# A change to a kernel

A Trainium2 kernel in raw Bass. Each change is traced through the code before it is run; then its result is given, and at the end why.

## The inputs

From the reference program:

~~~python
D_MODEL = 1024
BATCH = 1
SEQ = 1024
DEPTH = 1
CHUNK = 64
RET_HEADS = 8
RET_DQK = 64
RET_DV = 128
SB_HEADS = 8
SB_DH = 64
SB_BLOCK = 128
D_FF = 4 * D_MODEL
ROPE_BASE = 10000.0
EPS = 1e-6
RET_QK = RET_HEADS * RET_DQK
RET_V = RET_HEADS * RET_DV
SB_W = SB_HEADS * SB_DH
IN_SPLITS = (RET_QK, RET_QK, RET_V, RET_V, SB_W, SB_W, SB_W, D_MODEL, D_MODEL)
D_IN = 2 * RET_QK + 2 * RET_V + 3 * SB_W + 2 * D_MODEL
kernel_name = "hybrid_retention_stickbreaking_block"
_drawn_inputs = setup_inputs
def setup_inputs(seed: int = 0) -> dict:
    key = jax.random.key(seed)
    ks = jax.random.split(key, 18)
    nrm = jax.random.normal
    f32 = jnp.float32
    x = nrm(ks[0], (BATCH, SEQ, D_MODEL), f32)
    c = nrm(ks[1], (BATCH, D_MODEL), f32)
    offset = jax.random.randint(ks[2], (BATCH, 1), 0, 256, dtype=jnp.int32) * CHUNK
    positions = (offset + jnp.arange(SEQ, dtype=jnp.int32)[None, :]).astype(jnp.int32)
    ada_w = nrm(ks[3], (DEPTH, D_MODEL, 6 * D_MODEL), f32) * D_MODEL ** -0.5
    ada_b = 0.01 * nrm(ks[4], (DEPTH, 6 * D_MODEL), f32)
    pre_mix_g = 1.0 + 0.02 * nrm(ks[5], (DEPTH, D_MODEL), f32)
    post_mix_g = 1.0 + 0.02 * nrm(ks[6], (DEPTH, D_MODEL), f32)
    pre_ffn_g = 1.0 + 0.02 * nrm(ks[7], (DEPTH, D_MODEL), f32)
    post_ffn_g = 1.0 + 0.02 * nrm(ks[8], (DEPTH, D_MODEL), f32)
    w_in = nrm(ks[9], (DEPTH, D_MODEL, D_IN), f32) * D_MODEL ** -0.5
    ret_gn_g = 1.0 + 0.02 * nrm(ks[10], (DEPTH, RET_V), f32)
    w_ret_branch = nrm(ks[11], (DEPTH, RET_V, D_MODEL), f32) * RET_V ** -0.5
    w_sb_branch = nrm(ks[12], (DEPTH, SB_W, D_MODEL), f32) * SB_W ** -0.5
    w_out = nrm(ks[13], (DEPTH, D_MODEL, D_MODEL), f32) * D_MODEL ** -0.5
    w_ff1 = nrm(ks[14], (DEPTH, D_MODEL, D_FF), f32) * D_MODEL ** -0.5
    w_ff2 = nrm(ks[15], (DEPTH, D_FF, D_MODEL), f32) * D_FF ** -0.5
    return {"x": x, "c": c, "positions": positions, "ada_w": ada_w, "ada_b": ada_b,
            "pre_mix_g": pre_mix_g, "post_mix_g": post_mix_g, "pre_ffn_g": pre_ffn_g,
            "post_ffn_g": post_ffn_g, "w_in": w_in, "ret_gn_g": ret_gn_g,
            "w_ret_branch": w_ret_branch, "w_sb_branch": w_sb_branch, "w_out": w_out,
            "w_ff1": w_ff1, "w_ff2": w_ff2}
def setup_inputs(seed=0):
    import zlib
    import numpy as np
    out = dict(_drawn_inputs(seed))
    spreads = {}
    factors = {'ada_b': 3.199,
     'pre_mix_g': 3.441,
     'post_mix_g': 4.805,
     'pre_ffn_g': 53.121,
     'post_ffn_g': 81.11,
     'ret_gn_g': 60.729}
    for name, (base, spread) in spreads.items():
        noise = np.random.default_rng([zlib.crc32(name.encode()), seed]).standard_normal(out[name].shape)
        drawn = base * np.exp(spread * noise) if base else spread * noise
        out[name] = __import__('jax').numpy.asarray(drawn.astype(out[name].dtype))
    for name, factor in factors.items():
        out[name] = (out[name] * factor).astype(out[name].dtype)
    return out
~~~

## The kernel

This version passes the check below. Parts that the changes do not touch are left out, as marked.

~~~python
import math
from contextlib import ExitStack
import numpy as np
import concourse.bass as bass
from concourse import mybir
P = 128
D = 1024
S = 1024
T = S // P
KC = D // P
HALF = 512
CHUNK = 64
# ... lines 13 to 19 left out
GATE_G, GATE_TILES = 2, 16
RET_G, RET_TILES = 4, 18
# ... lines 22 to 27 left out
PC_GATE = PC_STICK + 3 * STICK_G
PC_MERGE = PC_GATE + 3 * GATE_G
PC_OUT = PC_MERGE + MERGE_G
# ... lines 31 to 49 left out
ADA_V = 8
# ... lines 51 to 59 left out
MIX = [(c, slice(0, S)) for c in (4, 5, 6, 7, 0, 1)] + [(c, slice(th * HALF, (th + 1) * HALF)) for th in range(2) for c in (2, 3)]
UNITS = tuple(u for i in range(T) for u in ([(i, 0, i + 1, True)] if i < 4 else [(i, i - 3, i + 1, True), (i, 0, i - 3, False)]))
N_UNITS = len(UNITS)
ALL_UNITS = 4 * N_UNITS
FIRST_UNIT = tuple(k for k, u in enumerate(UNITS) if u[3])
LAST_UNIT = tuple(k for k, u in enumerate(UNITS) if u[1] == 0)
STICK_TILE = ([("q", 0, 0), ("k", 0, 0)] +
              [("v", 0, t) for t in range(4)] + [("q", 0, 1), ("k", 0, 1), ("v", 0, 4), ("v", 0, 5), ("q", 1, 0), ("v", 0, 6), ("k", 1, 0), ("v", 0, 7)] +
              [("q", 1, 1), ("k", 1, 1), ("q", 2, 0), ("k", 2, 0)] + [("v", 1, t) for t in range(4)] +
              [("q", 2, 1), ("k", 2, 1), ("v", 1, 4), ("v", 1, 5), ("q", 3, 0), ("v", 1, 6), ("k", 3, 0), ("v", 1, 7)] +
              [("q", 3, 1), ("k", 3, 1)] + [("a", 0, j) for j in range(4)])
TILE_AT = {t: n for n, t in enumerate(STICK_TILE)}
SLOT_FREE = {TILE_AT["k", 0, 1]: 2, TILE_AT["v", 0, 7]: 3, TILE_AT["k", 1, 1]: 4, TILE_AT["k", 2, 1]: 5, TILE_AT["v", 1, 7]: 6, TILE_AT["k", 3, 1]: 7}
LOW_AFTER = tuple(sum(t[0] in "qk" for t in STICK_TILE[:n]) for n in range(len(STICK_TILE) + 1))
STICK_BESIDE = {
    0: ((2, 0, 8), (3, 0, 8)), 1: ((4, 0, 8), (5, 0, 8)), 2: ((6, 0, 8),), 3: ((7, 0, 8), (8, 0, 8)), 4: ((9, 0, 8),),
    5: ((10, 0, 4),), 6: ((10, 4, 8),), 7: ((11, 0, 8),), 8: ((12, 0, 4),), 9: ((12, 4, 8),), 10: ((13, 0, 8),),
    12: ((14, 0, 5),), 13: ((14, 5, 8), (15, 0, 3)), 14: ((15, 3, 8),), 15: ((16, 0, 4),), 16: ((16, 4, 8),), 17: ((17, 0, 4),),
    18: ((17, 4, 8),), 19: ((18, 0, 8),), 20: ((19, 0, 8),), 21: ((20, 0, 8),), 22: ((21, 0, 8),),
    24: ((22, 0, 5),), 25: ((22, 5, 8), (23, 0, 3)), 26: ((23, 3, 8),), 27: ((24, 0, 8),), 28: ((25, 0, 8),), 29: ((26, 0, 4),),
    30: ((26, 4, 8),), 31: ((27, 0, 8),), 32: ((28, 0, 4),), 33: ((28, 4, 8),), 34: ((29, 0, 8),),
# ... lines 81 to 88 stand in the diff
P1, P4, P6, P5, P7, P3, P2 = range(7)
P_FSLOT = (0, 1, 2, 0, 1, 2, 0)
P_WSLOT = (0, 1, 2, 3, 0, 1, 2)
H_ORDER = ((0, 0), (0, 1), (1, 0), (1, 1), (2, 0), (2, 1), (3, 1), (3, 0))
H_TOKENS = tuple((c, th) for th in range(2) for c in range(4))
C_FREE = (28 - FF_TILES, 32 - FF_TILES, 0, 24 - FF_TILES)
W_FREE = (2, 4, 6, 8, 12, 16, 20)
W_FREE_TOKENS = (5, 6, 7, 8, 12, 16, 20)
F_FREE = (0, 28 - FF_TILES, 32 - FF_TILES, 12, 16, 20, 24)
E_P1, E_P4, E_P6, E_P5, E_P7, E_P3, E_P2 = 0, 4, 8, 12, 16, 24, 28
FF_PLAIN = 2
Q1, Q2, Q6, Q7, Q5, Q4, Q3 = range(7)
O_R11, O_R12, O_S2, O_S3, O_S1, O_R22, O_S4 = range(7)
Q_WSLOT = (0, 1, 2, 3, 0, 1, 2)
Q_RING = (0, 1, 2, 0, 1, 2, 0)
P_WSLOT_W = (3, 0, 1, 2, 3, 0, 2)
F_FREE_W = (8, 0, 4, 12, 16, 20, 24)
W_UNITS, W_TILES, W_COPIES, W_ADDS, FF2_TILES = 14, 14, 6, 8, 28
TL_W = TL_FF + FF_PLAIN * FF_TILES
LAST_T = (4, 5, 6, 7, 0, 1, 2, 3)
SUM_SLOT = tuple((p + 1) % 3 for p in range(8))
# ... lines 110 to 133 left out
A_RAW, A_SUM, A_PHI, A_WHI, A_WLO = (2 * RET_G, 5 * RET_G), 4 * RET_G, 2 * RET_G, 7 * RET_G, 9 * RET_G
# ... lines 135 to 143 left out
        self.eng, self.sem, self.n, self.add = eng, sem, 0, None
# ... lines 145 to 149 left out
        self.add, self.first, self.per = it * per, self.n, per
    def leave(self, turns):
        assert self.n - self.first == self.per, (self.n - self.first, self.per)
        self.n, self.add = self.first + turns * self.per, None
def build_block(nc, x, wstream, ada, ada_rows, smalls, pos, ident, maskd, dprime, adab, postg, out, m1_dram, mods, x2_dram, ops, aops):
# ... lines 155 to 158 left out
    with ctx:
# ... lines 160 to 178 left out
        with ExitStack() as c:
            a_hi = sb("a_hi", [P, KC, S], f32r, c)
            a_lo = sb("a_lo", [P, KC, S], f32r, c)
# ... lines 182 to 184 left out
        with ExitStack() as c:
            ada_s = sb("ada_s", [P, 2 * ADA_V + 4, D], f32, c)
# ... lines 187 to 266 left out
        def sum_parts(k, n):
            slot, cols = SUM_SLOT[2 * k + n // 2], slice(n % 2 * HALF, (n % 2 + 1) * HALF)
            return f_hi[:, slot, n % 2, :], f_lo[:, slot, n % 2, :], fs_f[:, 3 + slot, cols]
# ... lines 270 to 283 left out
        ps = ctx.enter_context(nc.psum_tensor("ps", [P, 8, HALF], f32))
# ... lines 285 to 289 left out
        def chunk_bank(u):
            return ps[:, 2 + u % 4 if u < 8 else 4 + (u - 8) % 3, :]
        def ada_at(n):
            return n if n < ADA_V else n + 4
# ... lines 294 to 310 left out
        w_split, stick_whi, out_whi = sem("w_split"), sem("stick_whi"), sem("out_whi")
        gemm_done = sem("gemm_done")
        ev_act, ev_dve = sem("ev_act"), sem("ev_dve")
        ada_sum, n1_sc = sem("ada_sum"), sem("n1_sc")
        ada_acc, ada_row_in = sem("ada_acc"), [sem(f"ada_row_in{n}") for n in range(ADA_RING)]
        ada_mm, ada_ev, mods_out = sem("ada_mm"), sem("ada_ev"), sem("mods_out")
        act_own, dve_own = sem("act_own"), sem("dve_own")
        ang_ready, trig_done = sem("ang_ready"), sem("trig_done")
        n1_root, n1_x, n1_tr, n1_split = sem("n1_root"), sem("n1_x"), sem("n1_tr"), sem("n1_split")
        ada_in = [sem(f"ada_in{n}") for n in range(ADA_V + 1)]
# ... lines 321 to 326 left out
        as_val, as_hi, as_out = sem("as_val"), sem("as_hi"), sem("as_out")
        ret_raw, rr_in = [sem("ret_raw0"), sem("ret_raw1")], [sem("rr_in_x"), sem("rr_in_a"), sem("rr_in_b")]
        ret_val, r_wsum, r_wph, r_whi, r_wlo, rot_part = sem("ret_val"), sem("r_wsum"), sem("r_wph"), sem("r_whi"), sem("r_wlo"), sem("rot_part")
# ... lines 330 to 350 left out
        def _(sp):
# ... lines 352 to 366 left out
            for n in range(ADA_V - 1):
                ada_load(n, 2 * n, 2 * n + 2)
            for n in range(ADA_V - 1, ADA_V + 1):
                ada_load(n, n + 7, n + 8)
            def piece_in(n):
                for h in range(2):
                    load(wstream[2 * n + h, :, :], h, (w_split, 4 * n + 2 * h - 2))
# ... lines 374 to 403 left out
            ret_load(0, 0, B12, w_split, 4 * PC_MERGE - 2)
            ret_load(1, 0, B11, w_split, 4 * PC_MERGE)
            ada_rows_in(26, 32)
            ret_load(1, 0, B22, r_wlo, 1)
# ... lines 408 to 411 left out
            for g in range(RET_G):
                tl = TL_RET + RET_TILES * g
                if g:
                    ret_load(1, g, B22, r_wlo, 9 * g + 1)
# ... lines 416 to 419 left out
                ret_load(0, g, BGA, r_wlo, 9 * g + 5)
# ... lines 421 to 424 left out
                ret_load(1, g, BGB, r_wlo, 9 * g + 7)
                if g + 1 < RET_G:
                    ret_load(0, g + 1, B12, r_wlo, 9 * g + 8)
# ... lines 428 to 430 left out
                    ret_load(1, g + 1, B11, r_wlo, 9 * g + 9)
# ... lines 432 to 439 left out
            def a_sums(o, slot, *after):
                sp.wait_ge(*after)
                for part, a in enumerate((a_hi, a_lo)):
                    dst = extra[:, part, :, :] if slot == 0 else a[:, 4:8, 0:HALF]
                    sp.dma_start(dst.bitcast(f32), aops[o, :, part, :, :]).then_inc(rr_in[slot], 16)
            sp.wait_ge(r_wlo, 9 * RET_G)
# ... lines 446 to 465 left out
            sp.wait_ge(r_wlo, A_WLO + 14)
            with sp.Fori(PC_MERGE, PC_FF) as n:
                for slot in range(2):
                    load(wstream[ds(2 * n + slot, 1), :, :].rearrange("a p n -> (a p) n"), slot,
                         (w_split, 4 * n + 2 * slot - 2))
# ... lines 471 to 475 left out
            for c in range(2):
                load(unit(0, c), c, (w_split, 4 * PC_FF - 2 + 2 * c))
# ... lines 478 to 550 left out
        def _(pool):
            def piece(n, use, slot, free):
                if free is not None:
                    pool.wait_ge(gemm_done, free)
                for h in range(2):
                    part = slice(h * RAW, (h + 1) * RAW)
                    pool.wait_ge(raw_full[h], 16 * use)
                    nc.gpsimd.tensor_tensor(w_hi[:, slot, part], raw[:, h, :], zero[:, 0:1].broadcast_to([P, RAW]), ALU.add).then_inc(w_split, 1)
                    pool.wait_ge(w_split, 4 * n + 2 * h + 1)
                    nc.gpsimd.tensor_tensor(w_lo[:, slot, part], raw[:, h, :], w_hi[:, slot, part].bitcast(f32),
                                            ALU.subtract).then_inc(w_split, 1)
            nc.gpsimd.memset(zero[:, :], 0.0).then_inc(zero_set, 1)
            pool.wait_ge(zero_set, 1)
            for n in range(PC_GATE + 2):
                for h in range(2):
                    part = slice(h * RAW, (h + 1) * RAW)
                    pool.wait_ge(stick_whi, 2 * n + h + 1)
                    if n == 1 and h == 0:
                        pool.wait_ge(ada_ev, 4)
                    nc.gpsimd.tensor_tensor(w_lo[:, n % 2, part], raw[:, h, :], w_hi[:, n % 2, part].bitcast(f32),
                                            ALU.subtract).then_inc(w_split, 2)
# ... lines 572 to 578 left out
            def ret_low(slot, src, *ready):
                if ready:
                    pool.wait_ge(*ready)
                nc.gpsimd.tensor_tensor(w_lo4[:, slot, :], src, w_hi4[:, slot, :].bitcast(f32), ALU.subtract).then_inc(r_wlo, 1)
# ... lines 583 to 620 left out
            def a_low(n, h, value):
                slot = a_slot(n, h)
                nc.gpsimd.tensor_tensor(w_lo4[:, slot, :], value, w_hi4[:, slot, :].bitcast(f32), ALU.subtract).then_inc(r_wlo, 1)
# ... lines 624 to 633 left out
            for i in range(MERGE_G):
                if i < 2:
                    pool.wait_ge(ar_mm, 24 + 4 * i)
                piece(PC_MERGE + i, RAW_MERGE // 2 + i + 1, i % 2, None if i < 2 else TL_MERGE + MERGE_TILES * (i - 1))
            for j in range(5):
                piece(PC_OUT + j, RAW_OUT // 2 + j + 1, j % 2, TL_OUT + OUT_TILES * (j - 1))
            for j in range(5, OUT_G):
                for h in range(2):
                    part = slice(h * RAW, (h + 1) * RAW)
                    pool.wait_ge(out_whi, 2 * (j - 5) + h + 1)
                    nc.gpsimd.tensor_tensor(w_lo[:, j % 2, part], raw[:, h, :], w_hi[:, j % 2, part].bitcast(f32),
                                            ALU.subtract).then_inc(w_split, 2)
# ... lines 646 to 767 left out
        def _(pe):
# ... lines 769 to 777 left out
            def piece_T(n, slot, xh, xl, free, bank=lambda j: pg[:, j % 4, :], chunks=KC, cols=256, order=TT, after=None):
                pe.wait_ge(w_split, 4 * n + 4)
                for j, (m, th) in enumerate(order):
                    if free(j) is not None:
                        pe.wait_ge(*free(j))
                    tile(bank(j),
                         lambda k: tuple(w[:, slot, k * cols + m * P:k * cols + (m + 1) * P] for w in (w_hi, w_lo)),
# ... lines 785 to 788 left out
            def piece_N(n, slot, xh, xl, free, chunks=KC, cols=256, after=None, tiles=range(T), bank=lambda t: pg[:, t % 4, 0:256], ready=None):
                pe.wait_ge(w_split, 4 * n + 4)
                for t in tiles:
                    if free(t) is not None:
                        pe.wait_ge(*free(t))
                    tile(bank(t),
                         lambda k: (xh[:, k, t * P:(t + 1) * P], xl[:, k, t * P:(t + 1) * P]),
                         lambda k: tuple(w[:, slot, k * cols:(k + 1) * cols] for w in (w_hi, w_lo)),
# ... lines 797 to 802 left out
            def x_transposed(u):
# ... lines 804 to 806 left out
                if 4 <= u < KC:
                    pe.wait_ge(n1_split, 2 * (u - 3))
                if u >= 11:
                    pe.wait_ge(n1_split, 2 * (u - 2))
                for q in range(4):
                    last = nc.tensor.transpose(chunk_bank(u)[:, q * P:(q + 1) * P],
                                               x_slot(4 * th + q)[:, c * P:(c + 1) * P], id_f[:, :])
                last.then_inc(n1_tr, 1)
            def ada_columns(v, rows_, vector, start, stop):
                for c in range(KC):
                    at = KC * (c // 4) + 4 * v + c % 4
                    last = nc.tensor.matmul(ps[:, 7, at:at + 1], rows_[:, c * P:(c + 1) * P], vector,
                                            start=(start and c == 0), stop=stop, skip_group_check=True)
                return last
            def ada_slice(n):
                v, k = divmod(n, ADA_V)
                if n == 2:
                    pe.wait_ge(c_ready, 2)
                pe.wait_ge(ada_in[n // 2 if n < 15 else 8], 16)
                return ada_columns(v, ada_s[:, ada_at(n), :], silu_c[:, k:k + 1], n == 2, False)
            def ada_summed(v):
                pe.wait_ge(ada_sum, ADA_SUMS[v])
                return ada_columns(v, sg[:, v, :, :].rearrange("p h n -> p (h n)"), ones[:, 0:1], False, True)
            def keep_busy(n):
                for q in range(n):
                    nc.tensor.transpose(ps[:, 6, q % 4 * P:(q % 4 + 1) * P], x_slot(q % 4)[:, 0:P], id_f[:, :])
# ... lines 833 to 841 stand in the diff
                return nc.tensor.matmul(outp, lo, r_hi_, start=False, stop=stop, skip_group_check=skip)
            def scores(U):
                G, k = divmod(U, N_UNITS)
                i, b0, b1, diagonal = UNITS[k]
                w = (b1 - b0) * P
                if k in (0, 4):
                    pe.wait_ge(qk_low, LOW_AFTER[TILE_AT["k", G, k // 4] + 1])
                if U:
                    pe.wait_ge(sg_done, 4 * U - 2)
                hi, lo = qk_hi[G % 2], qk_lo[G % 2]
                for n, (a, b) in enumerate(((hi, hi), (lo, hi), (hi, lo))):
                    for h in range(2):
                        rows_ = slice(64 * h, 64 * h + 64)
                        last = nc.tensor.matmul(z_bank(2 * U + h, w), a[rows_, 0, i * P:(i + 1) * P], b[rows_, 1, b0 * P:b1 * P],
                                                start=(n == 0), stop=(n == 2 and not diagonal))
                        if n == 2 and not diagonal:
                            last.then_inc(z_done, 1)
                if diagonal:
                    for h in range(2):
                        nc.tensor.matmul(z_bank(2 * U + h, w)[:, w - P:w], id_b[:, :], msk_b[:, :], start=False, stop=True).then_inc(z_done, 1)
# ... lines 862 to 891 left out
            def stick_tile(n, k0=0, k1=KC):
# ... lines 893 to 895 left out
                if k0 == 0:
                    pe.wait_ge(w_split, 4 * piece + 4)
                    if n >= 4:
                        pe.wait_ge(*((ev_act, EA_STICK + n - 1) if STICK_TILE[n - 2][0] in "va" else (qk_low, LOW_AFTER[n - 1])))
                for k in range(k0, k1):
                    if kind == "v":
                        l, r_ = ((a[:, k, tok * P:(tok + 1) * P] for a in (a_hi, a_lo)), (w[:, slot, k * 256:(k + 1) * 256] for w in (w_hi, w_lo)))
                    else:
                        m, th = ("qk".index(kind), tok) if kind in "qk" else TT[tok]
                        l, r_ = ((w[:, slot, k * 256 + m * P:k * 256 + (m + 1) * P] for w in (w_hi, w_lo)),
                                 (a[:, k, th * HALF:(th + 1) * HALF] for a in (a_hi, a_lo)))
                    last = passes(tile_bank(n)[:, 0:256 if kind == "v" else HALF], *l, *r_, k == 0, k == KC - 1)
                if k1 == KC:
                    last.then_inc(gemm_done, 1)
            def gate_tile(j):
                m, th = TT[j]
                pe.wait_ge(w_split, 4 * (PC_GATE + 1) + 4)
                if j < 3:
                    pe.wait_ge(sg_done, 4 * ALL_UNITS - 4 + 2 * j)
                else:
                    pe.wait_ge(ev_act, EA_GATE + 3)
                tile(pg[:, j, :], lambda k: tuple(w[:, 1, k * 256 + m * P:k * 256 + (m + 1) * P] for w in (w_hi, w_lo)),
# ... lines 918 to 925 stand in the diff
                stick_tile(0, k, k + 1)
                stick_tile(1, k, k + 1)
                if k < 4:
                    x_transposed(4 + k)
            for u in CHUNKS_AFTER[1]:
                x_transposed(u)
            for U in range(ALL_UNITS + 2):
                if U == 2:
                    pe.wait_ge(n1_split, 32)
                if U >= 2:
                    weights_transposed(U - 2)
                if U < ALL_UNITS:
                    scores(U)
                for n, k0, k1 in STICK_BESIDE.get(U, ()):
                    stick_tile(n, k0, k1)
                    for u in CHUNKS_AFTER.get(n, ()):
                        x_transposed(u)
                if U >= ALL_UNITS - 1:
                    gate_tile(U - ALL_UNITS + 1)
                if U >= 2:
                    times_v(U - 2)
            def ada_row(v):
                pe.wait_ge(ada_acc, 8 * v + 8)
                if v == 3:
                    pe.wait_ge(ada_ev, 4 + 2 * v)
# ... lines 951 to 953 left out
            for g in range(GATE_G):
                ea, ev = EA_GATE + 8 * g, EV_GATE + 8 * g
                n = PC_GATE + 3 * g
                if g:
                    piece_T(n, g % 2, a_hi, a_lo, lambda j: (ev_dve, ev - 3 + j))
                    ada_row(1)
                    piece_T(n + 1, 1 - g % 2, a_hi, a_lo, lambda j: (ev_act, ea + j + 1))
# ... lines 961 to 964 left out
                piece_T(n + 2, g % 2, sbt_hi, sbt_lo, lambda j: (ev_act, ea + j + 5) if j < 4 else (ev_dve, ev + j - 3),
                        chunks=4, cols=HALF, order=tuple((m, th) for m in range(4) for th in range(2)))
                ada_row(3 * g)
            def ret_group(g):
# ... lines 969 to 979 left out
                def ret_product(n):
                    part, o, slot, bank, start = RET_PROD[n]
                    slot = RET_SLOT[g][slot]
                    pe.wait_ge(r_wlo, 9 * g + n + 1)
# ... lines 984 to 987 left out
                    for t in range(4):
                        if t % 2 == 0 and bank_free(n, t // 2) is not None:
                            pe.wait_ge(*bank_free(n, t // 2))
                        for k in range(4):
                            if o is not None:
                                cols = slice(k * HALF + t * P, k * HALF + (t + 1) * P)
                                left = (sum_hi[:, cols], sum_lo[:, cols])
                            else:
                                cols = slice(part[1] * HALF + t * P, part[1] * HALF + (t + 1) * P)
                                left = tuple(a[:, part[0] + k, cols] for a in (a_hi, a_lo))
# ... lines 998 to 1001 left out
                        if g:
                            for u in {(0, 1): (0, 1), (0, 3): (2,), (1, 1): (3,)}.get((n, t), ()):
# ... lines 1004 to 1014 left out
                def g_steps(lo, hi):
                    for step in range(lo, hi):
                        (m, th), k = TT[step // KC], step % KC
                        out_ = pg[:, step // KC, :]
                        (wh, wl), (xh, xl) = ((a[:, RET_SLOT[g][k // 4 * 3], k % 4 * 256 + m * P:k % 4 * 256 + (m + 1) * P] for a in (w_hi4, w_lo4)),
                                              (a[:, k, th * HALF:(th + 1) * HALF] for a in (a_hi, a_lo)))
                        if step in (0, 4):
                            pe.wait_ge(r_wlo, 9 * g + 8 + step // 4)
# ... lines 1023 to 1070 left out
            def a_operand(n, k):
                if n in (A_P6, A_P5):
                    return tuple(extra[:, part, k, :] for part in range(2))
                c, th = {A_P1: (0, 0), A_P4: (4, 1)}.get(n, (4, 0))
                return tuple(a[:, c + k, th * HALF:(th + 1) * HALF] for a in (a_hi, a_lo))
# ... lines 1076 to 1081 left out
            for n in range(7):
# ... lines 1083 to 1087 left out
                for m in range(4):
                    h, out_ = m // 2, ps[:, A_BANKS[n][m], :]
                    if m % 2 == 0:
                        pe.wait_ge(r_wlo, A_WLO + 2 * n + h + 1)
# ... lines 1092 to 1097 left out
                    for u in {(A_P1, 0): (0, 1), (A_P1, 2): (2,), (A_P1, 3): (3,)}.get((n, m), ()):
                        r_transposed(RET_G - 1, u)
            pe.wait_ge(r_lo_done, 4 * RET_G)
            for i in range(MERGE_G):
                piece_T(PC_MERGE + i, i % 2, r_hi, r_lo,
# ... lines 1103 to 1113 left out
            for p in range(OUT_G):
# ... lines 1115 to 1121 left out
                piece_N(PC_OUT + p, p % 2, a_hi, a_lo,
# ... lines 1123 to 1236 left out
        def _(act):
# ... lines 1238 to 1243 left out
            def piece_high(n, h):
                act.wait_ge(raw_full[h], 16 * (n + 1))
                nc.scalar.activation(w_hi[:, n % 2, h * RAW:(h + 1) * RAW], raw[:, h, :], ACT.Copy).then_inc(stick_whi, 1)
            piece_high(0, 0)
            piece_high(0, 1)
            def square_x(i):
                if i in (0, 2) or i >= 4:
                    act.wait_ge(x_rows_in[i // 2 if i < 4 else i - 2], 16)
                own(nc.scalar.activation(sq[:, :], x_slot(i), ACT.Square, scale=D ** -0.5, accum_out=tiny[:, i:i + 1]))
            def root_x(th):
                nc.scalar.activation(tiny[:, 16 + 4 * th:20 + 4 * th], tiny[:, 4 * th:4 * th + 4], ACT.Sqrt,
                                     bias=tiny[:, 91:92]).then_inc(n1_root, 1)
            def scale_x(u):
                c = u % KC
                act.wait_ge(n1_tr, u + 1)
                nc.scalar.activation(chunk_bank(u), chunk_bank(u), ACT.Identity, bias=shift1[:, c:c + 1],
                                     scale=scale1[:, c:c + 1]).then_inc(n1_sc, 1)
            for i in range(4):
                square_x(i)
            root_x(0)
            act.wait_ge(n1_recip, 1)
            for i in range(4):
                nc.scalar.activation(x_slot(i), x_slot(i), ACT.Copy, scale=tiny[:, 24 + i:25 + i]).then_inc(n1_x, 1)
            act.wait_ge(ang_ready, 2)
            nc.scalar.activation(sinT[:, :, :], ang[:, :, :], ACT.Sin).then_inc(trig_done, 1)
            nc.scalar.activation(cosT[:, :, :], angk[:, :, :], ACT.Sin, bias=tiny[:, 90:91], scale=-1.0).then_inc(trig_done, 1)
# ... lines 1270 to 1281 stand in the diff
                bank = tile_bank(n)
                act.wait_ge(gemm_done, TL_STICK + n + 1)
                if kind == "v":
                    nc.scalar.activation(vs[:, at, tok, :, :].rearrange("p a d -> p (a d)"), bank[:, 0:256], ACT.Copy).then_inc(ev_act, 1)
                elif kind == "a":
                    m, th = TT[tok]
                    nc.scalar.activation(m1s[:, m, th * HALF:(th + 1) * HALF], bank, ACT.Sigmoid).then_inc(ev_act, 1)
                else:
                    nc.scalar.activation(qk_hi[at % 2][:, "qk".index(kind), tok * HALF:(tok + 1) * HALF], bank, ACT.Copy,
                                         scale=SB_DH ** -0.5 if kind == "q" else 1.0).then_inc(ev_act, 1)
            def sums_high(k, pair):
                act.wait_ge(as_val, 12 * k + (5, 8)[pair])
                if 2 * k + pair:
                    act.wait_ge(as_out, 32 * (2 * k + pair))
                for n in range(2):
                    nc.scalar.activation(as_r[:, 4 + n, :], as_f[:, 2 * pair + n, :], ACT.Copy).then_inc(as_hi, 1)
            def sums_store(k, pair):
                parts = as_r[:, :, :].bitcast(f32).rearrange("p (a b) n -> p a b n", b=2)
                act.wait_ge(as_val, 12 * k + 10 + 2 * pair)
                for part, a in enumerate((pair, 2)):
# ... lines 1302 to 1307 left out
            for U in range(ALL_UNITS + 3):
                if U >= 3 and (U - 3) % N_UNITS in LAST_UNIT:
# ... lines 1310 to 1312 left out
                    nc.scalar.activation(sbt_f[:, G, i * P:(i + 1) * P], px[:, 2, 0:P], ACT.Copy).then_inc(sbt_ready, 1)
                if 2 <= U < ALL_UNITS + 2:
# ... lines 1315 to 1317 left out
                    nc.scalar.activation(aT[:, :, 0:w], px[:, 0:2, 0:w], ACT.Copy).then_inc(at_ready, 1)
# ... lines 1319 to 1329 left out
                for n, _, k1 in STICK_BESIDE.get(U, ()):
# ... lines 1331 to 1338 left out
                    for u in CHUNKS_AFTER.get(n, ()):
# ... lines 1340 to 1344 left out
            def row_out(v):
                act.wait_ge(ada_mm, 2 + v + 1)
                for hv in range(2):
                    nc.scalar.activation(acc[0:1, v, hv, :], ada_bank(v, hv), ACT.Copy).then_inc(ada_ev, 1)
                act.wait_ge(ada_ev, 4 + 2 * v + 2)
# ... lines 1350 to 1368 left out
            def ret_high(slot, src, *waits):
                for w in waits:
                    act.wait_ge(*w)
                nc.scalar.activation(w_hi4[:, slot, :], src, ACT.Copy).then_inc(r_whi, 1)
            def ret_copy(dst, bank, done):
                act.wait_ge(gemm_done, done)
                nc.scalar.activation(dst.rearrange("p t n -> p (t n)"), ps[:, bank, :], ACT.Copy).then_inc(ev_act, 1)
            def r_high(g, u):
                th, h = divmod(u, 2)
                act.wait_ge(r_gated, 4 * g + u + 1)
                nc.scalar.activation(r_hi[:, 2 * g + h, th * HALF:(th + 1) * HALF], wide[:, u % 2, :], ACT.Copy).then_inc(r_hi_done, 1)
            def ret_group(g):
# ... lines 1381 to 1409 left out
                for i in range(T):
                    act.wait_ge(qk_tr, 8 * g + i + 1)
                    nc.scalar.activation(qkT[:, i, :], px[:, i % 2, 0:256], ACT.Copy).then_inc(qkT_ready, 1)
                    for h in range(2):
                        part = qk[:, i, P + 64 * h:P + 64 * h + 64]
                        last = nc.scalar.activation(part, part, ACT.Copy, scale=sm[:, C_KDEC + 2 * g + h:C_KDEC + 2 * g + h + 1])
                    last.then_inc(kdec_done, 1)
                for i in range(T):
                    act.wait_ge(o_done, 8 * g + i + 1)
                    nc.scalar.activation(qk[:, i, :].rearrange("p (h n) -> p h n", h=2),
                                         o_banks, ACT.Copy).then_inc(o_copied, 1)
# ... lines 1421 to 1433 left out
            def a_high(n, h):
# ... lines 1435 to 1437 left out
                nc.scalar.activation(w_hi4[:, a_slot(n, h), :], a_place(A_SOURCE[n][h]), ACT.Copy).then_inc(r_whi, 1)
            def a_copy(n, c, th):
                for m in range(4):
                    act.wait_ge(ar_mm, 4 if n == A_P1 else 4 * n + m + 1)
                    nc.scalar.activation(gated(c + m, th), ps[:, A_X[m], :], ACT.Copy).then_inc(ar_copy, 1)
            def a_sigmoid(q):
                fh, th = A_QUAD[q]
                for m in range(4):
                    act.wait_ge(ar_add, 4 * q + m + 1)
                    nc.scalar.activation(gated(4 * fh + m, th), gated(4 * fh + m, th), ACT.Sigmoid).then_inc(ar_sig, 1)
            a_copy(A_P1, 0, 0)
            a_high(A_P6, 0)
            a_high(A_P6, 1)
            a_high(A_P7, 0)
            a_high(A_P7, 1)
            a_copy(A_P6, 4, 0)
            a_high(A_P5, 0)
            a_high(A_P5, 1)
            a_sigmoid(0)
            a_copy(A_P7, 0, 1)
            for n in (A_P4, A_P3):
# ... lines 1459 to 1468 stand in the diff
                nc.scalar.activation(a_hi[:, c, cols], m1[:, c, cols], ACT.Copy).then_inc(mix_hi, 1)
            act.wait_ge(gemm_done, TL_OUT)
            xv = x.rearrange("(t p) d -> p t d", p=P)
            act.dma_start(gtg1, halves(mods[0:1, :].broadcast_to([P, D]))).then_inc(rows_in, 16)
            act.dma_start(x_hi[:, 0:2, :], halves(adab[2:3, :].broadcast_to([P, D]))).then_inc(rows_in, 16)
            act.dma_start(x_hi[:, 2:4, :], halves(postg[0:1, :].broadcast_to([P, D]))).then_inc(rows_in, 16)
            for q in range(4):
                act.dma_start(x_lo[:, 2 * q:2 * q + 2, :], halves(xv[:, q, :])).then_inc(x_in[0], 16)
            scratch = gate[:, :, :].rearrange("p a n -> p (a n)")
            def root_mean_square(src, mean, root, sem, squares=scratch):
                own(nc.scalar.activation(squares, src, ACT.Square, scale=D ** -0.5, accum_out=mean))
                nc.scalar.activation(root, mean, ACT.Sqrt, bias=tiny[:, 91:92]).then_inc(sem, 1)
            def square_y(t):
                act.wait_ge(ev_act, EA_OUT + (16 if t < 4 else 29 + t - 4))
                root_mean_square(y[:, t, :], tiny[:, t:t + 1], tiny[:, 16 + t:17 + t], y_root)
            def square_x2(t):
                act.wait_ge(x2_ready, t + 1)
                act.dma_start(x2_dram[:, t, :], y[:, t, :]).then_inc(x2_out, 16)
                root_mean_square(y[:, t, :], tiny[:, 8 + t:9 + t], tiny[:, 24 + t:25 + t], x2_root)
            def scale_h2(u):
# ... lines 1489 to 1492 left out
            def out_high(j, h):
                act.wait_ge(raw_full[h], 16 * (RAW_OUT // 2 + j + 1))
                act.wait_ge(gemm_done, TL_OUT + OUT_TILES * (j - 1))
                nc.scalar.activation(w_hi[:, j % 2, h * RAW:(h + 1) * RAW], raw[:, h, :], ACT.Copy).then_inc(out_whi, 1)
            def ff_high(c):
                act.wait_ge(raw_full[c % 2], 16 * (RAW_FF // 2 + c // 2 + 1))
                act.wait_ge(gemm_done, TL_FF - 4 if c < 2 else TL_FF)
                nc.scalar.activation(w_hi4[:, c, :], raw[:, c % 2, :], ACT.Copy).then_inc(ff_whi, 1)
            act.wait_ge(cols_ready, 1)
            for e in range(OUT_TILES * OUT_G):
# ... lines 1503 to 1507 left out
                nc.scalar.activation(y[:, 4 * (e // 16) + q, p * 256:(p + 1) * 256], pg[:, e % 4, 0:256], ACT.Copy).then_inc(ev_act, 1)
# ... lines 1509 to 1536 left out
            def w_high(slot, src, free, *ready):
                act.wait_ge(*ready)
                act.wait_ge(gemm_done, free)
                nc.scalar.activation(w_hi4[:, slot, :], src, ACT.Copy).then_inc(ff_whi, 1)
# ... lines 1541 to 1549 left out
            def sums_high(k):
                for n, ready in enumerate((5, 6, 6, 8)):
                    hi, _, value = sum_parts(k, n)
                    act.wait_ge(s_val, 12 * k + ready)
                    nc.scalar.activation(hi, value, ACT.Copy).then_inc(s_hi, 1)
            def ff_group(g):
# ... lines 1556 to 1560 left out
                def f_high(i, src, *ready):
                    act.wait_ge(*ready)
                    act.wait_ge(gemm_done, tl + F_FREE[i])
                    nc.scalar.activation(f_hi[:, P_FSLOT[i], :, :], src, ACT.Copy).then_inc(ff_hi, 1)
# ... lines 1565 to 1615 left out
            def unit_high(slot, src, free, ready):
                act.wait_ge(*ready)
                act.wait_ge(*free)
                nc.scalar.activation(w_hi4[:, slot, :], src, ACT.Copy).then_inc(ff_whi, 1)
# ... lines 1620 to 1623 left out
            def copied(g, n, c, th, bank):
                turn = g - FF_PLAIN
                act.wait_ge(h_mm, W_TILES * turn + (1, 2, 5, 6, 7, 8)[n])
                nc.scalar.activation(hid[:, c, th * HALF:(th + 1) * HALF], bank, ACT.Copy).then_inc(h_copy, 1)
# ... lines 1628 to 1634 left out
            def f_high_w(g, i, src, *ready):
                act.wait_ge(*ready)
                act.wait_ge(gemm_done, w_tiles(g) + F_FREE_W[i])
                nc.scalar.activation(f_hi[:, P_FSLOT[i], :, :], src, ACT.Copy).then_inc(ff_hi, 1)
            def hidden_part(g, seconds):
# ... lines 1640 to 1664 left out
                if isinstance(g, int):
                    act.wait_ge(ff_sq, 8 * g + 6)
                    act.wait_ge(gemm_done, tl + 4)
                    nc.scalar.activation(f_hi[:, 2, :, :], a21, ACT.Copy).then_inc(ff_hi, 1)
# ... lines 1669 to 1689 left out
            def ff_last(g):
# ... lines 1691 to 1698 left out
                nc.scalar.activation(f_last_hi, a12, ACT.Copy).then_inc(ff_hi, 1)
# ... lines 1700 to 1712 left out
            for d in range(2):
                cols = slice(d * HALF, (d + 1) * HALF)
                act.wait_ge(ff_ev, FF_EVS * (FF_G - 1) + 2 * T - 1 + d)
                own(nc.scalar.activation(t4[:, cols], y[:, t, cols], ACT.Square, scale=D ** -0.5, accum_out=tiny[:, 92 + d:93 + d]))
# ... lines 1717 to 1720 left out
        def _(dve):
# ... lines 1722 to 1734 left out
                last = V.tensor_scalar(ang[:, i, :], sm[:, C_FREQ:C_FREQ + 32], pos_f[:, i:i + 1], None, ALU.mult)
            own(last)
            big = 1.5 * 2.0 ** 23
            own(V.tensor_scalar(angk[:, :, :], ang[:, :, :], 1.0 / (2 * math.pi), big, ALU.mult, ALU.add))
            own(V.tensor_scalar(angk[:, :, :], angk[:, :, :], big, None, ALU.subtract))
            rest = 2 * math.pi
            for bits in (6, 15, 24, 40):
                part = math.floor(rest * 2.0 ** bits) / 2.0 ** bits if bits < 40 else float(np.float32(rest))
                rest -= part
                own(V.scalar_tensor_tensor(ang[:, :, :], angk[:, :, :], -part, ang[:, :, :], ALU.mult, ALU.add))
            pi = float(np.nextafter(np.float32(math.pi), np.float32(0)))
            V.tensor_scalar(ang[:, :, :], ang[:, :, :], pi, -pi, ALU.min, ALU.max).then_inc(ang_ready, 1)
            dve.wait_ge(ang_ready, 1)
            V.scalar_tensor_tensor(angk[:, :, :], ang[:, :, :], -1.0, ang[:, :, :], ALU.mult, ALU.max).then_inc(ang_ready, 1)
            dve.wait_ge(masks_in, 32)
            V.tensor_copy(id_b[:, :], id_f[:, :])
            own(V.tensor_copy(msk_b[:, :], msk_f[:, :]))
            def recip_x(th):
                dve.wait_ge(n1_root, th + 1)
                V.reciprocal(tiny[:, 24 + 4 * th:28 + 4 * th], tiny[:, 16 + 4 * th:20 + 4 * th]).then_inc(n1_recip, 1)
# ... lines 1755 to 1764 stand in the diff
                own(V.tensor_tensor(scale1[:, cs], ps[:, 7, 4 * v:4 * v + 4], sm[:, C_ADAB + 8 + 4 * v:C_ADAB + 12 + 4 * v], ALU.add))
                V.scalar_tensor_tensor(scale1[:, cs], scale1[:, cs], 1.0, sm[:, C_PREMIX + 4 * v:C_PREMIX + 4 * v + 4], ALU.add, ALU.mult).then_inc(ada_ev, 1)
                V.tensor_tensor(shift1[:, cs], ps[:, 7, KC + 4 * v:KC + 4 * v + 4], sm[:, C_ADAB + 4 * v:C_ADAB + 4 * v + 4], ALU.add).then_inc(ada_ev, 1)
            done = 0
            for n in range(2 * ADA_V):
                if n in ADA_PE:
                    continue
                v, k = divmod(n, ADA_V)
                sums = sg[:, v, :, :].rearrange("p h n -> p (h n)")
                dve.wait_ge(ada_in[n // 2 if n < 15 else 8], 16)
                if k == 0:
                    last = V.tensor_scalar(sums, ada_s[:, ada_at(n), :], silu_c[:, k:k + 1], None, ALU.mult)
                else:
                    dve.wait_ge(ada_sum, done)
                    last = V.scalar_tensor_tensor(sums, ada_s[:, ada_at(n), :], silu_c[:, k:k + 1], sums, ALU.mult, ALU.add)
                last.then_inc(ada_sum, 1)
                done += 1
                if n == 1:
# ... lines 1783 to 1791 stand in the diff
            recip_x(1)
            dve.wait_ge(n1_recip, 2)
            for i in range(4, T):
                V.tensor_scalar(x_slot(i), x_slot(i), tiny[:, 24 + i:25 + i], None, ALU.mult).then_inc(n1_x, 1)
            def low(n):
                kind, at, tok = STICK_TILE[n]
                m, cols = "qk".index(kind), slice(tok * HALF, (tok + 1) * HALF)
                dve.wait_ge(ev_act, EA_STICK + n + 1)
                V.scalar_tensor_tensor(qk_lo[at % 2][:, m, cols], tile_bank(n), 1.0 if m else SB_DH ** -0.5,
                                       qk_hi[at % 2][:, m, cols].bitcast(f32), ALU.mult, ALU.subtract).then_inc(qk_low, 1)
            def a_sums(k, start, end):
                def step(n, out_, in0, in1, op, after=0):
                    if after:
                        dve.wait_ge(as_val, 12 * k + after)
                    V.tensor_tensor(out_, in0, in1, op).then_inc(as_val, 1)
                (h11, l11), (h21, l21), (h12, l12), (h22, l22) = (
                    tuple(a[:, c, th * HALF:(th + 1) * HALF].bitcast(f32) for a in (a_hi, a_lo))
                    for c, th in ((k, 0), (k, 1), (4 + k, 0), (4 + k, 1)))
                x2_, x3, x1, x4 = (as_f[:, n, :] for n in range(4))
                for n in range(start, end):
                    if n == 0:
                        if k:
                            dve.wait_ge(as_out, 64 * k)
                        step(1, x1, h11, l11, ALU.add)
                    elif n == 1:
                        step(2, x3, x1, h21, ALU.subtract, 1)
                    elif n == 2:
                        step(3, x3, x3, l21, ALU.subtract, 2)
                    elif n == 3:
                        step(4, x2_, h22, x3, ALU.subtract, 3)
                    elif n == 4:
                        step(5, x2_, x2_, l22, ALU.add, 4)
                    elif n == 5:
                        step(6, x1, x2_, x1, ALU.add, 5)
                    elif n == 6:
                        step(7, x4, h12, x2_, ALU.subtract)
# ... lines 1828 to 1834 stand in the diff
            for u in CHUNKS_AFTER[1]:
                split_x(u)
            pads = 0
            for U in range(ALL_UNITS):
                G, k = divmod(U, N_UNITS)
                _, b0, b1, diagonal = UNITS[k]
                w, slot = (b1 - b0) * P, U % 2
                pad = uu[:, slot, :, HALF:HALF + 1]
                if k == 1 and G:
                    V.memset(pad, 1.0).then_inc(pad_set, 1)
                    pads += 1
                if pads:
                    dve.wait_ge(pad_set, pads)
                for h in range(2):
                    run = uu[:, slot, h, HALF - w:HALF if diagonal else HALF + 1][:, ::-1]
                    dve.wait_ge(sg_done, 4 * U + 2 * h + 1)
                    V.tensor_tensor_scan(run, run, run, 1.0, ALU.mult, ALU.bypass).then_inc(scan_done, 1)
                dve.wait_ge(scan_done, 2 * U + 2)
                if k not in LAST_UNIT:
                    V.tensor_copy(uu[:, 1, :, HALF:HALF + 1], uu[:, 0, :, 0:1]).then_inc(pad_set, 1)
# ... lines 1855 to 1857 left out
                for n, _, k1 in STICK_BESIDE.get(U, ()):
                    if k1 == KC and STICK_TILE[n][0] in "qk":
                        low(n)
                    for u in CHUNKS_AFTER.get(n, ()):
                        split_x(u)
                if U == SUM_FIRST[0]:
                    dve.wait_ge(n1_split, 4 * KC)
# ... lines 1865 to 1902 left out
            def ret_group(g, sub, it):
# ... lines 1904 to 1989 left out
                def low(u):
                    th, h = divmod(u, 2)
                    cols = slice(th * HALF, (th + 1) * HALF)
                    dve.wait_ge(r_hi_done, 4 * g + u + 1)
                    hi, lo = (t[:, ds(2 * g + h, 1), cols].rearrange("p a n -> p (a n)") for t in (r_hi, r_lo))
# ... lines 1995 to 2022 left out
            def merge(i, after=None):
                g = MERGE_ORDER[i]
                for j in range(4):
                    m, th = TT[j]
                    c, cols = 2 * g + m, slice(th * HALF, (th + 1) * HALF)
# ... lines 2028 to 2031 left out
                    V.tensor_tensor(m1[:, c, cols], m1[:, c, cols], gated(c, th), ALU.add).then_inc(gl_mm, 1)
                    if after:
                        after(j)
            def split_mixed(lo, hi):
                for u in range(lo, hi):
                    c, cols = MIX[u]
                    dve.wait_ge(mix_hi, u + 1)
                    V.tensor_tensor(a_lo[:, c, cols], m1[:, c, cols], a_hi[:, c, cols].bitcast(f32), ALU.subtract).then_inc(mix_lo, 1)
# ... lines 2040 to 2095 left out
            def split_h2(u):
                th, c = divmod(u, KC)
                cols = slice(th * HALF, (th + 1) * HALF)
                dve.wait_ge(n2_sc, u + 1)
                V.tensor_copy(r_hi[:, c, cols], px[:, u % 4, :]).then_inc(n2_split, 1)
                dve.wait_ge(n2_split, 2 * u + 1)
                V.tensor_tensor(r_lo[:, c, cols], px[:, u % 4, :], r_hi[:, c, cols].bitcast(f32), ALU.subtract).then_inc(n2_split, 1)
# ... lines 2103 to 2125 left out
            def times_gain(d):
                cols, t = slice(d * HALF, (d + 1) * HALF), LAST_T[-1]
                dve.wait_ge(ff_ev, FF_EVS * (FF_G - 1) + 2 * T - 1 + d)
                V.tensor_tensor(y_gain[:, cols], y[:, t, cols], gtg2[:, cols], ALU.mult).then_inc(fin_gain, 1)
            def finish_last():
# ... lines 2131 to 2134 left out
                for d in range(2):
                    cols = slice(d * HALF, (d + 1) * HALF)
                    V.scalar_tensor_tensor(y[:, t, cols], y_gain[:, cols], tiny[:, 32 + t:33 + t], rl_f[:, t, cols],
# ... lines 2138 to 2326 left out
def weight_pieces(w_in, w_ret, w_sb, w_out, w_ff1, w_ff2):
    at = dict(zip(("qr", "kr", "vr", "gr", "qs", "ks", "vs", "ar", "as"), np.cumsum((0,) + IN_SPLITS[:-1])))
    def tall(w, *cols):
        block = np.concatenate([w[:, a:a + n] for a, n in cols], axis=1)
# ... lines 2331 to 2333 left out
    ps = []
# ... lines 2335 to 2375 left out
def kernel(x, c, positions, ada_w, ada_b, pre_mix_g, post_mix_g, pre_ffn_g, post_ffn_g,
# ... lines 2377 to 2380 left out
    cols = lambda v: np.asarray(v).reshape(-1, P).T
# ... lines 2382 to 2384 left out
    smalls = np.concatenate([cols(A(c)[0]), cols(A(pre_mix_g)[0]), cols(A(pre_ffn_g)[0])] + [cols(ab[v]) for v in range(6)]
                            + [cols(A(ret_gn_g)[0]), kdec, row2, row, chunk, freq], axis=1)
# ... lines 2387 to 2412 left out
~~~

## The check

Each version is built for the chip and then run in the instruction-level simulator with its race detector on. The run must end, and the outputs must be finite and agree with the reference within bounds. A version can fail by a data race, a semaphore race, a deadlock, NaN or inf, wrong values, a read of memory that it has not written, or a refusal by the build. The simulator fills memory that was never written with NaN and refuses most reads of bytes that still belong to an earlier tile. The race detector takes semaphore waits and drains, with what follows from them, as order. Queue order serves between TensorE's matmuls and transposes, except in the row-tile case below; on another engine it does not order a compute instruction's write after an earlier compute instruction's read, whatever the distance. It also counts as data races, when nothing orders them, two engines on one PSUM bank and 32-partition quadrant, reads included; two matmuls from different row tiles of one tiling mode into one bank and quadrant; and two Pool instructions in which different Q7 cores both read or both write the same 16 partitions, the cores being counted from each operand's start partition. A wait on an engine's compute instruction covers its earlier compute instructions. Most reads of SBUF or PSUM bytes last written under another tensor's name are refused, padding included.

## Change 1, to the kernel above

~~~diff
--- before.py
+++ after.py
@@ -81,8 +81,8 @@
     36: ((30, 0, 5),), 37: ((30, 5, 8), (31, 0, 3)), 38: ((31, 3, 8),), 39: ((32, 0, 4),), 40: ((32, 4, 8),), 41: ((33, 0, 4),),
     42: ((33, 4, 8),), 43: ((34, 0, 4),), 44: ((34, 4, 8),), 45: ((35, 0, 4),), 46: ((35, 4, 8),)}
 CHUNKS_AFTER = {1: (8, 9, 10), 2: (11, 12, 13), 3: (14, 15)}
-ADA_PE = (2, 10, 12, 14)
-ADA_SUMS = (7, 12)
+ADA_PE = (2, 10)
+ADA_SUMS = (7, 14)
 ADA_RING = 3
 ADA_ORDER = (1, 0, 2, 4, 3, 5)
 TT = ((0, 0), (1, 0), (0, 1), (1, 1))
@@ -833,9 +833,11 @@
             ada_slice(2)
             for u in range(4):
                 x_transposed(u)
-            keep_busy(16)
+            keep_busy(4)
             ada_summed(0).then_inc(ada_mm, 1)
-            keep_busy(24)
+            keep_busy(4)
+            pe.wait_ge(ada_ev, 2)
+            ada_slice(ADA_PE[1])
             def passes(outp, hi, lo, r_hi_, r_lo_, start, stop, skip=False):
                 nc.tensor.matmul(outp, hi, r_hi_, start=start, stop=False, skip_group_check=skip)
                 nc.tensor.matmul(outp, hi, r_lo_, start=False, stop=False, skip_group_check=skip)
@@ -918,8 +920,7 @@
                      lambda k: tuple(a[:, k, th * HALF:(th + 1) * HALF] for a in (a_hi, a_lo)), KC)
             for k in range(KC):
                 if k == 4:
-                    for n in ADA_PE[1:]:
-                        ada_slice(n)
+                    keep_busy(30)
                     ada_summed(1).then_inc(ada_mm, 1)
                     keep_busy(12)
                 pe.wait_ge(n1_split, 2 * (k + 1))
@@ -1270,12 +1271,15 @@
             act.wait_ge(ada_ev, 2)
             for u in range(4):
                 scale_x(u)
+                act.wait_ge(n1_sc, u + 1)
+                nc.scalar.activation(a_hi[:, u, 0:HALF], chunk_bank(u), ACT.Copy).then_inc(as_hi, 1)
             piece_high(1, 0)
             piece_high(1, 1)
+            for u in range(4, KC):
+                square_x(u)
             act.wait_ge(ada_ev, 4)
             for u in range(4, KC):
                 scale_x(u)
-                square_x(u)
             root_x(1)
             def high(n):
                 kind, at, tok = STICK_TILE[n]
@@ -1459,10 +1463,10 @@
                 for h in range(2):
                     a_high(n, h)
             a_sigmoid(1)
+            a_sigmoid(2)
             act.wait_ge(r_lo_done, 4 * RET_G)
-            act.wait_ge(r_wlo, A_WLO + 14)
+            act.wait_ge(w_split, 4 * PC_MERGE + 1)
             act.dma_start(m1[:, :, :], m1_dram[:, :, :]).then_inc(m1_in, 16)
-            a_sigmoid(2)
             a_sigmoid(3)
             for u, (c, cols) in enumerate(MIX):
                 act.wait_ge(gl_mm, 2 + (4 * (u // 2 + 1) if u < 6 else 14 if u < 8 else 16))
@@ -1755,10 +1759,13 @@
             def split_x(u):
                 th, c = divmod(u, KC)
                 cols = slice(th * HALF, (th + 1) * HALF)
-                dve.wait_ge(n1_sc, u + 1)
-                V.tensor_copy(a_hi[:, c, cols], chunk_bank(u)).then_inc(n1_split, 1)
-                dve.wait_ge(n1_split, 2 * u + 1)
-                V.tensor_tensor(a_lo[:, c, cols], chunk_bank(u), a_hi[:, c, cols].bitcast(f32), ALU.subtract).then_inc(n1_split, 1)
+                if u < 4:
+                    dve.wait_ge(as_hi, u + 1)
+                else:
+                    dve.wait_ge(n1_sc, u + 1)
+                    V.tensor_copy(a_hi[:, c, cols], chunk_bank(u)).then_inc(n1_split, 1)
+                    dve.wait_ge(n1_split, 2 * u + 1)
+                V.tensor_tensor(a_lo[:, c, cols], chunk_bank(u), a_hi[:, c, cols].bitcast(f32), ALU.subtract).then_inc(n1_split, 2 if u < 4 else 1)
             def modulation(v):
                 cs = slice(4 * v, 4 * v + 4)
                 dve.wait_ge(ada_mm, v + 1)
@@ -1783,9 +1790,8 @@
                     recip_x(0)
                 if n == ADA_V:
                     modulation(0)
-                if n == ADA_V + 1:
-                    for u in range(4):
-                        split_x(u)
+                for u in {ADA_V + 1: (0,), ADA_V + 3: (1, 2), ADA_V + 4: (3,)}.get(n, ()):
+                    split_x(u)
             modulation(1)
             for u in range(4, KC):
                 split_x(u)
@@ -1828,7 +1834,7 @@
                     elif n == 7:
                         step(8, x4, x4, l12, ALU.add, 7)
                     else:
-                        dve.wait_ge(as_hi, 4 * k + n - 8 + 1)
+                        dve.wait_ge(as_hi, 4 + 4 * k + n - 8 + 1)
                         step(n + 1, as_r[:, n - 8, :], as_f[:, n - 8, :], as_r[:, 4 + n % 2, :].bitcast(f32), ALU.subtract, 8 if n == 8 else 0)
             low(0)
             low(1)
~~~

### Trace

1. Hunks in order.
 - Constants: `ADA_PE` becomes (2, 10) and `ADA_SUMS` becomes (7, 14).
 - TensorE before the stick phase: shorter `keep_busy`, then `pe.wait_ge(ada_ev, 2)` and `ada_slice(10)` into PSUM bank 7.
 - TensorE at `k == 4`: the slices give way to `keep_busy(30)` on bank 6.
 - ScalarE: for u<4 it copies the chunk bank into `a_hi` and increments `as_hi`. `square_x(4..7)` moves ahead of the wait `ada_ev` 4.
 - ScalarE before the merge: `a_sigmoid(2)` moves up, and the m1 load waits on `w_split` instead of `r_wlo`.
 - VectorE: `split_x` for u<4 waits on `as_hi` and increments `n1_split` by 2. The splits spread over n = 9, 11, 12. The `as_hi` wait in `a_sums` gains 4.

2. Constants. VectorE skips n = 2 and 10, so v=0 gives 7 sums and v=1 gives n = 8, 9, 11..15, also 7. `done` ends at 14, which matches `ADA_SUMS`. At n=11, `dve.wait_ge(ada_sum, done)` waits for 9 (7, then n=8 and 9): right. Slices 12 and 14 are new to VectorE. It waits `ada_in[6]` and `ada_in[7]`, which `ada_load(6, 12, 14)` and `ada_load(7, 14, 15)` fill.

3. Does the earlier `ada_slice(10)` spoil bank 7? Its flags are start False. Slice 2 had start only at c=0, which clears the bits of the bank. v=0 then set bits on columns 0..3 and 8..11. v=1 uses 4..7 and 12..15, whose bits are still clear, so the first write overwrites. The Trainium skill's page on PSUM states that bits are per quadrant and column, so v=0 columns do not set those of v=1. `ada_summed(1)` then adds. The sum is complete.

4. Could that matmul meet VectorE in bank 7? `modulation(0)` reads `ps[:, 7, ...]` twice, and its last read carries the second `ada_ev` increment. `pe.wait_ge(ada_ev, 2)` needs both. `modulation(1)` waits `ada_mm` 2, after slice 10 on the same queue. No overlap remains.

5. Does the new PE wait close a cycle? `ada_ev` 2 needs VectorE at n=8, which needs `ada_mm` 1 from `ada_summed(0)`, issued earlier on TensorE. That needs `ada_sum` 7 and the loads. TensorE then waits `n1_split` 2, from `split_x(0)` at n=9, which needs `as_hi` 1. ScalarE gets there with `ada_ev` 2 and `n1_tr` 1, and the transposes 0..3 are issued before slice 10. The chain runs forward.

6. The split dictionary: keys 9, 11, 12 for u = 0; 1, 2; 3. A key in `ADA_PE` would be lost to `continue`, but 10 is not a key and 12 is no longer in `ADA_PE`. All four splits run. TensorE at k=3 waits `n1_split` 8, met after n=12; at k=4 `ada_summed(1)` waits 14, reached at n=15 without further help from TensorE.

7. Counts of `n1_split`: u=0..3 add 2 each, giving 8. At u=4 the copy gives 9, and the wait is `2 * u + 1` = 9. The total is 32, which agrees with `dve.wait_ge(n1_split, 4 * KC)`. TensorE waits are all even, so losing the odd values for u<4 costs nothing.

8. PSUM banks 2..5 at u<4. `scale_x(u)` writes bank 2+u; `act.wait_ge(n1_sc, u + 1)` orders the copy after it. VectorE reads the bank only after `as_hi` u+1, which that copy raises. ScalarE's next access is another bank. `x_transposed(4)` rewrites bank 2 after `n1_split` 2, and that subtract followed the copy. ScalarE and VectorE do not share a bank at once.

9. The new writer of `a_hi`. The two `ExitStack` blocks and the `n + 4` gap suggest that `ada_s` overlays `a_hi` and `a_lo`: `a_hi` chunks 0..3 would be slots 0..3. Is ScalarE's write ordered after their readers? `act.wait_ge(ada_ev, 2)` follows `modulation(0)`, hence `ada_mm` 1, hence `ada_slice(2)` and all seven VectorE sums. Slots 0..3 are dead. `a_lo` chunks 0..3 would be slots 8..11, which `ada_at` skips. Chunks 4..7 are split after `modulation(1)`, which follows the reads of both engines. TensorE reads `a_hi` after `n1_split`, so ScalarE's write reaches it through VectorE's wait. ScalarE also owns the f32r Copy form elsewhere; it is SBUF output, legal.

10. `as_hi` now holds 4 before the sums. At k=0, n=8 the wait is 5, the first `sums_high` increment; n=11 gives 8. At k=1, n=8 it is 9. These match two increments per pair. `sums_store` waits on `as_val`, whose steps followed `as_hi`. Lines 1302 to 1307 are not shown.

11. `square_x(4..7)` earlier: it needs `x_rows_in[2..5]` and writes `sq` and `tiny[:, 4..7]`. `sq` was already written by squares 0..3 and again later; likely its bytes hold no live data between. Can it stall `ada_ev` 4? That value needs `as_hi` 4 and TensorE, all before the squares; the x loads stand in lines not shown. `root_x(1)` still follows all four squares, and VectorE scales rows 4..7 only after `n1_root` 2.

12. `keep_busy(30)` writes bank 6 and reads `x_slot(0..3)`, as the 12 behind it do. Bank 6 serves a chunk first at u=10, later on the same queue.

13. The m1 load. Is the dropped `r_wlo` A_WLO+14 lost? `w_split` stands at 4*PC_MERGE after the earlier pieces, as `ret_load(1, 0, B11, w_split, 4 * PC_MERGE)` shows. One more comes from Pool's first merge instruction, behind every `a_low`; the new wait covers them and adds `ar_mm` 24. Cycle test: that piece needs the SP load behind `r_wlo` A_WLO+14 and products 0..5, whose high parts Pool (0 and 1) and ScalarE (2 to 5) issued earlier.

14. `a_sigmoid(2)` waits `ar_add` 9..12. Would those need m1? The adds take product banks; `merge` needs merge tiles that follow all seven products on TensorE. The adds' own lines are not shown, and nothing printed ties them to `m1_in`. `r_lo_done` is raised by earlier VectorE work.

15. Weighing: no fault appears. The riskiest new access is ScalarE's write of `a_hi[:, u, 0:HALF]` over possible `ada_s` slots; `act.wait_ge(ada_ev, 2)` closes it, and `dve.wait_ge(as_hi, u + 1)` closes the reader. The residue is unseen load placement and add order. The forecast is a pass.

Verdict before the run: it passes the check (chance of passing: 85 in 100).

### Result

The version passed the check. It also gave the right result on a Trainium2 chip.

## Why change 1 passed

A near version failed with a data race:

~~~text
PsumBankConflict: PSUM bank conflict (core 0): PE WRITE(ps) and the earlier DVE READ(ps) both use PSUM bank 7, partitions 0-31, and nothing orders them: the earlier instruction is DVE instruction #36 and engine PE is only synchronized with DVE instructions through #32.
Prior Instruction I-12322 : DVE TensorTensor out=[dt.float32@shift1_set:[[8, 128], [1, 4]]] in=[dt.float32@ps_set+3592:[[4096, 128], [1, 4]], dt.float32@sm_set+24:[[140, 128], [1, 4]]] op=AluOpType.add  update:S[ada_ev]++1
[cut]
~~~

From that version to this one:

~~~diff
--- before.py
+++ after.py
@@ -836,4 +836,6 @@
             keep_busy(4)
             ada_summed(0).then_inc(ada_mm, 1)
+            keep_busy(4)
+            pe.wait_ge(ada_ev, 2)
             ada_slice(ADA_PE[1])
             def passes(outp, hi, lo, r_hi_, r_lo_, start, stop, skip=False):
@@ -1789,7 +1791,6 @@
                 if n == ADA_V:
                     modulation(0)
-                if n == ADA_V + 1:
-                    for u in range(4):
-                        split_x(u)
+                for u in {ADA_V + 1: (0,), ADA_V + 3: (1, 2), ADA_V + 4: (3,)}.get(n, ()):
+                    split_x(u)
             modulation(1)
             for u in range(4, KC):
~~~

The easiest place to break was PSUM bank 7, because `ada_slice(ADA_PE[1])` now runs on TensorE while VectorE is near `modulation(0)`. Its matmuls write columns 4 to 7 and 12 to 15; `modulation(0)` reads columns 0 to 3 and 8 to 11. The columns are disjoint, but the check counts two engines on one bank and quadrant. The skill page on PSUM likewise says to guard by bank and quadrant, not by address.

`pe.wait_ge(ada_ev, 2)` keeps it right: the second `ada_ev` increment sits on the last of the two bank reads.

The near version issued `ada_slice(ADA_PE[1])` directly after `ada_summed(0)`. The message names the VectorE read at `ps_set+3592`, which is 7 × 512 + 8: bank 7, column 8, the `shift1` add that raises `ada_ev`. TensorE knew VectorE only through #32, likely the seventh sum behind `ada_summed(0)`; the read was #36. The message does not name the TensorE write; likely it is slice 10. The hunk that adds the wait removes exactly this gap. Slice 10 leaves the column sums whole: it starts no new group, and its columns' bits are still clear after slice 2's start.

The trace in hindsight. Step 4 decided it: both reads of `modulation(0)` come before `ada_ev` 2, and the near version's message confirms the hazard. Recounted: `ADA_SUMS` 7 and 14; `n1_split` 8 after u=3, 9 at the first copy of u=4, 32 in all; `as_hi` 5 to 8 at k=0 and 9 at k=1; `ar_mm` 24 covers products 0 to 5.

Step 9's overlay of `ada_s` on `a_hi` and `a_lo` is a guess from `n + 4`. Steps 10, 11, 13 and 14 lean partly on left-out lines (`sums_store`, the x loads, the place of `a_low`, the `ar_add` lines). The simulator pass and the right chip result settle those doubts for the runs made.

To carry over. When a matmul is moved earlier into a PSUM bank and quadrant that another engine still reads, check that TensorE is ordered after that engine's last read there, by a wait on that read or on a later compute instruction of that engine, or by what else follows from waits and drains, even where the columns are disjoint.
